# A change to a kernel

A Trainium2 kernel in raw Bass. Each change is traced through the code before it is run; then its result is given, and at the end why.

## The inputs

From the reference program:

~~~python
D_MODEL = 1024
BATCH = 1
SEQ = 256
DEPTH = 2
N_HEADS = 16
HEAD_DIM = D_MODEL // N_HEADS
D_FF = 4 * D_MODEL
N_A_LAYERS = DEPTH // 2
N_B_LAYERS = DEPTH - N_A_LAYERS
MOBA_BLOCK = 256
MOBA_TOPK = 3
MOBA_Q_CHUNK = 16
FOX_Q_BLOCK = 128
RMS_EPS = 1e-6
NEG_INF = -1e30
DEPTH_2 = 1
EXPAND = 2
D_MIX = EXPAND * D_MODEL
D_SSD = D_MIX // 2
D_MLA = D_MIX - D_SSD
SSD_HEAD_DIM = 64
SSD_HEADS = D_SSD // SSD_HEAD_DIM
SSD_GROUPS = 2
SSD_HPG = SSD_HEADS // SSD_GROUPS
SSD_STATE = 128
CONV_WIDTH = 4
CHUNK = 128
MLA_HEADS = 8
QK_NOPE = 64
QK_ROPE = 32
QK_DIM = QK_NOPE + QK_ROPE
V_HEAD = D_MLA // MLA_HEADS
Q_LORA = 384
KV_LORA = 256
ROPE_THETA = 10000.0
Q_BLOCK = 128
D_FF_2 = 2816
N_MOD = 9
EPS = 1e-6
D_CONV = D_SSD + 2 * SSD_GROUPS * SSD_STATE
IN_WIDTHS = (D_SSD, D_SSD, SSD_GROUPS * SSD_STATE, SSD_GROUPS * SSD_STATE,
             SSD_HEADS, Q_LORA, KV_LORA, QK_ROPE)
D_IN_PROJ = sum(IN_WIDTHS)
IN_SPLITS = tuple(int(v) for v in np.cumsum(IN_WIDTHS)[:-1])
def setup_inputs(seed=0):
    out = dict(first_inputs(seed))
    for name, value in second_inputs(seed + 1).items():
        if name != "x":
            out[name + "_2"] = value
    return out
def setup_inputs(seed=0):
    import zlib
    import numpy as np
    out = dict(_drawn_inputs(seed))
    spreads = {}
    factors = {'attn_norm': 8.0,
     'kv_norm': 8.0,
     'mlp_norm': 3.275,
     'final_norm': 2.708,
     'conv_b_2': 7.442,
     'd_skip_2': 7.442,
     'ssd_norm_w_2': 3.302,
     'q_norm_w_2': 8.0,
     'kv_norm_w_2': 3.142,
     'mla_norm_w_2': 3.257,
     'norm_ffn2_2': 3.438}
    for name, (base, spread) in spreads.items():
        noise = np.random.default_rng([zlib.crc32(name.encode()), seed]).standard_normal(out[name].shape)
        drawn = base * np.exp(spread * noise) if base else spread * noise
        out[name] = __import__('jax').numpy.asarray(drawn.astype(out[name].dtype))
    for name, factor in factors.items():
        out[name] = (out[name] * factor).astype(out[name].dtype)
    return out
~~~

## The kernel

This version passes the check below. Parts that the changes do not touch are left out, as marked.

~~~python
from contextlib import ExitStack
import numpy as np
import concourse.bass as bass
from concourse import mybir
ALU = mybir.AluOpType
ACT = mybir.ActivationFunctionType
AX_X = mybir.AxisListType.X
F32 = mybir.dt.float32
F32R = mybir.dt.float32r
I32 = mybir.dt.int32
U32 = mybir.dt.uint32
P = 128
S = 256
TT = S // P
D = 1024
CT = D // P
H = 16
DH = D // H
# ... lines 19 to 29 left out
SEG = S + P
Z0, XBC0, TAIL0 = 0, D, 2560
TAILW = 16 + QL + KVL + ROPE
DT0, CQ0, CKV0, KR0 = 0, 16, 16 + QL, 16 + QL + KVL
# ... lines 34 to 48 stand in the diff
U_TAIL = U_FFN1 + N_FFN
U_Z = U_TAIL + 4
U_UQ = U_Z + 4
U_UKV = U_UQ + 2
U_XBC = U_UKV + 2
U_OUT = U_XBC + 6
U_FFN2 = U_OUT + 8
U_END = U_FFN2 + N_FFN
# ... lines 57 to 59 left out
MLP_BODY = 3
FFN_BODY = 2
STAGES = ["attn0", "o0", "mlp0", "kv", "q", "o1", "mlp1", "ffn1", "mix", "lat", "mla", "ssd", "ffn2"]
PAIRS = {s: 3 if s == "lat" else 4 for s in STAGES}
PAIR0 = {s: sum(PAIRS[r] for r in STAGES[:i]) for i, s in enumerate(STAGES)}
# ... lines 65 to 68 left out
TBANK = [4, 6, 5, 7]
ROWS_A = [("attn_norm", 16), ("mlp_norm", 16), ("kv_norm", 8), ("norm_ffn1_2", 8), ("norm_mix_2", 8),
          ("norm_ffn2_2", 8), ("ssd_norm_w_2", 8), ("mla_norm_w_2", 8), ("q_norm_w_2", 3), ("kv_norm_w_2", 2),
          ("c_2", 8), ("conv_b_2", 12)]
ROWS_B = [("b_ada_2", 72), ("conv_w_2", 48)]
COL_A = {n: sum(k for _, k in ROWS_A[:i]) for i, (n, _) in enumerate(ROWS_A)}
COL_B = {n: sum(k for _, k in ROWS_B[:i]) for i, (n, _) in enumerate(ROWS_B)}
NA = sum(k for _, k in ROWS_A)
NB = sum(k for _, k in ROWS_B)
# ... lines 78 to 81 left out
def build(nc, t_in, out):
    g = t_in
    with ExitStack() as ctx:
# ... lines 85 to 89 left out
        whi = sb("whi", [P, RING, UNIT], F32R)
        wlo = sb("wlo", [P, RING, UNIT], F32R)
        x = sb("x", [P, TT, D])
        xn = sb("xn", [P, TT, D])
        ah = sb("ah", [P, CT, S], F32R)
        al = sb("al", [P, CT, S], F32R)
        bh = sb("bh", [P, CT, S], F32R)
        bl = sb("bl", [P, CT, S], F32R)
        hh = sb("hh", [P, MLP_BODY, 2, S], F32R)
        hl = sb("hl", [P, MLP_BODY, 2, S], F32R)
# ... lines 100 to 103 left out
        ident = sb("ident", [P, P])
# ... lines 105 to 107 left out
        cum = sb("cum", [P, S])
        vA = sb("vA", [P, NA])
        vB = sb("vB", [P, NB])
# ... lines 111 to 125 left out
        sm = sb("sm", [P, 8, TT * H])
        rowh = sb("rowh", [P, S], F32R)
        rowl = sb("rowl", [P, S], F32R)
        rowf = sb("rowf", [P, S])
        trig = sb("trig", [P, 4, 2 * TT * 16])
        posi = sb("posi", [P, TT], I32)
        ps = ctx.enter_context(nc.psum_tensor("ps", [P, 8, 512], F32))
# ... lines 133 to 139 left out
        qx = st[:, 0:4096].rearrange("p (h n) -> p h n", h=H)
        vt = st[:, 4096:6144].rearrange("p (t n) -> p t n", t=TT)
        kx = st[:, 6144:10240].rearrange("p (h n) -> p h n", h=H)
        aslot = st[:, 6144:6144 + ADA_RING * D].rearrange("p (b n) -> p b n", b=ADA_RING)
        aacc = st[:, 6144 + ADA_RING * D:6144 + (ADA_RING + 1) * D]
        rows = aacc.rearrange("p (j n) -> p j n", j=CT)
# ... lines 146 to 161 left out
        rB = gB[:, 0:S]
        rdiag = wflat[:, 1024:1024 + S].rearrange("p (t n) -> p t n", t=TT)
# ... lines 164 to 172 left out
        w_used = sem("w_used")
# ... lines 174 to 177 left out
        rrow_ps = sem("rrow_ps")
# ... lines 179 to 182 left out
        rows_T = sem("rows_T")
        vecs = sem("vecs")
# ... lines 185 to 190 left out
        in_hi = sem("in_hi")
        in_ready = sem("in_ready")
        dstep = sem("dstep")
        astep = sem("astep")
        pstep = sem("pstep")
        qk_copied = sem("qk_copied")
        tok_copied = sem("tok_copied")
        scored = sem("scored")
        krow_done = sem("krow_done")
# ... lines 200 to 205 left out
        f_copied = sem("f_copied")
        maxed = sem("maxed")
        exped = sem("exped")
# ... lines 209 to 225 left out
        f_done = sem("f_done")
# ... lines 227 to 230 left out
        lf_done = sem("lf_done")
        crow_ps = sem("crow_ps")
# ... lines 233 to 237 left out
        tok_copied2 = sem("tok_copied2")
# ... lines 239 to 276 left out
        qkv = tiles(g["moba_w_qkv"][0])
        foxq = tiles(g["fox_w_q"][0])
        wo = [tiles(g["w_o"][l]) for l in range(2)]
        wkv = tiles(g["w_kv"])
# ... lines 281 to 288 left out
        def slot(n):
            return n % RING
        def w_view(buf, s, kn, n):
            return buf[:, s, 0:kn * n].rearrange("p (c n) -> p c n", c=kn)
        def bank(b, n=512):
# ... lines 294 to 310 stand in the diff
            return dst[0:DH, 4 * quad + 1:4 * quad + 4:2]
        def unit_size(n):
            if U_TAIL <= n < U_Z:
                return 2 * TAILW
            if U_UQ <= n < U_XBC:
                return 768 if n == U_UQ + 1 else 2 * 768
# ... lines 317 to 319 left out
        def _(sp):
            for t in range(TT):
                sp.dma_start(x[:, t], g["x"][0, t * P:(t + 1) * P, :]).then_inc(x_landed, 16)
            def load(n, s, src, land=None):
# ... lines 324 to 326 left out
                sp.dma_start(w_view(raw, s, kn, w), src).then_inc(w_landed[s], 16)
            def a_units(n0, w, col0, count):
                for u in range(count):
                    load(n0 + u, slot(n0 + u), w[:, :, col0 + u * AW:col0 + (u + 1) * AW])
            def d_units(n0, w, k0, count, cols):
                for u in range(count):
                    load(n0 + u, slot(n0 + u), w[:, k0 + 2 * u:k0 + 2 * u + 2, cols])
# ... lines 334 to 356 left out
            def ffn_step(n0, k, i, j):
                gate_w, up_w, down_w = ffn[k]
                n = n0 + 2 + 3 * j
                col = i * (FFN_BODY * AW) + (j + 1) * AW
# ... lines 361 to 374 stand in the diff
            d_units(U_TAIL, win, 0, 4, slice(TAIL0, TAIL0 + TAILW))
            d_units(U_Z, win, 0, 4, slice(Z0, Z0 + D))
            load(U_UQ, slot(U_UQ), uq[:, 0:2, :])
            load(U_UQ + 1, slot(U_UQ + 1), uq[:, 2:3, :])
# ... lines 379 to 391 left out
        def _(pool):
            G = nc.gpsimd
            n = [0]
            def link(ins):
                n[0] += 1
                ins.then_inc(pstep, 1)
                pool.wait_ge(pstep, n[0])
# ... lines 399 to 402 left out
            G.tensor_copy(identr[:], ident[:]).then_inc(ident_done, 1)
# ... lines 404 to 419 left out
            for h in range(H):
                slope = float(np.float32(2.0 ** (-8.0 * (h + 1) / H)))
                G.tensor_scalar(kx[one, h], kx[one, h], slope * DH ** 0.5, None, ALU.mult).then_inc(krow_done, 1)
# ... lines 423 to 440 left out
        def _(act):
            A = nc.scalar
            done = [0]
            def split(n, s, size=UNIT):
                act.wait_ge(w_landed[s], landed(n, s))
                if not isinstance(n, int) or n >= RING:
                    act.wait_ge(w_used, used(n))
                A.activation(whi[:, s, 0:size], raw[:, s, 0:size], ACT.Copy).then_inc(w_hi, 1)
# ... lines 449 to 458 left out
            def splits(upto):
                while done[0] <= upto:
                    split(done[0], slot(done[0]), unit_size(done[0]))
                    done[0] += 1
# ... lines 463 to 469 left out
            def gained(stage_name, dst, gain, shift=None, npairs=4, bank_of=TBANK, ntiles=CT, first=0):
                for j in range(first, npairs):
                    act.wait_ge(tr_done, TR0[stage_name] + j + 1)
                    if stage_name == "q":
                        act.wait_ge(in_ready, PAIR0["kv"] + j + 1)
# ... lines 475 to 482 left out
                    ins.then_inc(in_hi, 1)
            def scale_rows(idx):
                act.wait_ge(r_ready, idx + 1)
                A.activation(xn[:, 1], x[:, 1], ACT.Copy, scale=newt[:, 2, 1:2]).then_inc(xn1_done, 1)
            def gate_copy(k, factor):
                act.wait_ge(gate_ps, k + 1)
                A.activation(gB[:, 0:512], bank(5), ACT.Copy, scale=factor)
# ... lines 490 to 497 stand in the diff
                    act.wait_ge(p_tr, hg - 1)
                b = h % 2
                A.activation(pb[:, b, 0:P], src(b)[:, 0:P], ACT.Exp, bias=nmx[:, b, 0:1], scale=scale,
                             accum_out=rs[:, 0, h:h + 1])
                A.activation(pb[:, b, P:SEG], src(b)[:, P:SEG], ACT.Exp, bias=nmx[:, b, 1:2], scale=scale,
                             accum_out=rs[:, 1, h:h + 1]).then_inc(exped, 1)
            def p_copy(hg, h):
                act.wait_ge(p_tr, hg + 1)
                if h >= 2:
                    act.wait_ge(pv_done, hg - 1)
                A.activation(pt[:, h % 2], bank(2 + h % 2, SEG), ACT.Copy).then_inc(p_copied, 1)
            def heads(h0, count, src, scale):
                for h in range(count):
                    head_exp(h0 + h, h, src, scale)
# ... lines 512 to 526 stand in the diff
                A.activation(dst, banks(b0, dst.shape[1]), ACT.Copy, scale=newt[:, 2, 0:1]).then_inc(tok_copied, 1)
            def chunk(cs, used_units, b, silu, buf):
                cs1 = cs + 1
                act.wait_ge(w_used, used_units)
# ... lines 531 to 533 left out
                if silu:
                    A.activation(hr, bank(b), ACT.Silu).then_inc(gated, 1)
                    act.wait_ge(h_sq, cs1)
                    A.activation(hh[:, buf].rearrange("p c n -> p (c n)"), hs, ACT.Copy).then_inc(h_hi, 1)
                else:
                    A.activation(hr, bank(b), ACT.Relu).then_inc(gated, 1)
                    act.wait_ge(gated, cs1)
                    A.activation(hh[:, buf].rearrange("p c n -> p (c n)"), hr, ACT.Square).then_inc(h_hi, 1)
# ... lines 542 to 567 left out
            col = lambda tab, cols, name, off=0: (lambda c: tab[:, cols[name] + off + c:cols[name] + off + c + 1])
            def load_rows(tbl, names, row0):
                for name, k in names:
# ... lines 571 to 575 left out
                    act.dma_start(rows[row0[name]:row0[name] + k, tbl, :], src).then_inc(landed_, 16)
# ... lines 577 to 582 left out
            act.wait_ge(vecs, 1)
# ... lines 584 to 596 left out
            act.dma_start(nB[:], bass.AP(g["final_norm"].tensor, 0, [[0, P], [1, D]])).then_inc(nb_landed, 16)
            splits(6)
            act.wait_ge(vecs, 2)
# ... lines 600 to 626 stand in the diff
            mlp(U_MLP1, CHUNK0["mlp1"])
            splits(U_FFN1 + 1)
            square(4)
# ... lines 630 to 641 left out
            act.wait_ge(w_used, TOK_END[2])
            A.activation(tail[:, 0], banks(0, TAILW), ACT.Copy).then_inc(tail_act, 1)
# ... lines 644 to 651 left out
            A.activation(sm[:, 2], sm[:, 1], ACT.Exp).then_inc(sp_exp, 1)
            A.activation(aexp[:], hb[:, 2], ACT.Exp).then_inc(al_exp, 1)
            act.wait_ge(sp_one, 2)
            A.activation(sm[:, 4], sm[:, 3], ACT.Ln).then_inc(sp_ln, 1)
# ... lines 656 to 658 left out
            for t in range(TT):
                act.wait_ge(w_used, TOK_END[3])
# ... lines 661 to 665 left out
            act.wait_ge(w_used, U_UKV)
            A.activation(qtok[:, 0], banks(4, 768), ACT.Copy).then_inc(mq_tok, 1)
            for half in range(2):
                act.wait_ge(w_used, U_UKV + 1 + half)
# ... lines 670 to 672 left out
                A.activation(vm[:, 0].rearrange("p (h n) -> p h n", h=HM)[:, 4 * half:4 * half + 4],
                             src[:, :, NOPE:192], ACT.Copy).then_inc(mq_tok, 1)
            splits(U_XBC + 1)
            for u in range(6):
# ... lines 677 to 679 left out
                for q in range(2):
                    c = 2 * u + q
                    ins = A.activation(conv_buf(u)[:, q], ps[:, u % 3, q * S:(q + 1) * S], ACT.Identity,
                                       scale=conv_w(3, c), bias=vA[:, COL_A["conv_b_2"] + c:COL_A["conv_b_2"] + c + 1])
# ... lines 684 to 686 left out
                dst = xsT[:, 2 * u:2 * u + 2] if u < 4 else bc[:, 2 * (u - 4):2 * (u - 4) + 2]
# ... lines 688 to 727 left out
        def _(dve):
# ... lines 729 to 731 left out
            def link(ins):
                n[0] += 1
                ins.then_inc(dstep, 1)
                dve.wait_ge(dstep, n[0])
            def split(u, s, size=UNIT):
# ... lines 737 to 740 left out
                V.tensor_tensor(wlo[:, s, 0:size], raw[:, s, 0:size], whi[:, s, 0:size].bitcast(F32),
                                ALU.subtract).then_inc(w_lo, 1)
            def splits(upto):
                while done[0] <= upto:
                    split(done[0], slot(done[0]), unit_size(done[0]))
                    done[0] += 1
# ... lines 747 to 763 left out
            def norm_row(j, k):
                dve.wait_ge(sq_done, 2 * j + 2)
                r = rstd(2, D, r_ready)
# ... lines 767 to 775 stand in the diff
                V.tensor_scalar(xn[:, 0], x[:, 0], r[:, 0:1], None, ALU.mult).then_inc(xn_done, 1)
            def flat(a):
                return a.rearrange("p c n -> p (c n)")
            def gained(stage_name, hi, lo, gain, shift=None, npairs=4, bank_of=TBANK, ntiles=CT, first=0):
                for j in range(first, npairs):
                    dve.wait_ge(in_hi, PAIR0[stage_name] + j + 1)
                    for q in range(min(2, ntiles - 2 * j)):
# ... lines 783 to 787 left out
                        else:
                            if j >= 2 and q == 0:
                                dve.wait_ge(in_ready, PAIR0[stage_name] + j - 1)
                            ins = V.tensor_scalar(tmp2[:, j % 2, q * S:(q + 1) * S], src, gain(c), shift(c),
                                                  ALU.mult, ALU.add)
                    if shift is not None:
                        link(ins)
                        ins = V.tensor_tensor(flat(lo[:, 2 * j:2 * j + 2]), tmp2[:, j % 2],
                                              flat(hi[:, 2 * j:2 * j + 2]).bitcast(F32), ALU.subtract)
# ... lines 797 to 806 stand in the diff
                ins.then_inc(qk_copied, 1)
            def tok_copy(idx, b0, dst):
                dve.wait_ge(w_used, TOK_END[idx])
                V.tensor_scalar(dst, banks(b0 + 2, dst.shape[1]), newt[:, 2, 1:2], None, ALU.mult).then_inc(tok_copied2, 1)
            def head_max(hg, h, src, scale):
                b = h % 2
                V.reduce_max(mx[:, b, 0:1], src[:, 0:P], AX_X)
                link(V.reduce_max(mx[:, b, 1:2], src[:, P:SEG], AX_X))
                if h >= 2:
                    dve.wait_ge(exped, hg - 1)
                V.tensor_scalar(nmx[:, b], mx[:, b], -scale, None, ALU.mult).then_inc(maxed, 1)
            def o_half(hg, count, half):
                dve.wait_ge(exped, hg)
                hs_ = slice(half * count // 2, (half + 1) * count // 2)
                link(V.reciprocal(rinv[:, :, hs_], rs[:, :, hs_]))
                dve.wait_ge(pv_done, hg)
                w = D // count
                for t in range(TT):
                    V.tensor_tensor(xn[:, t, half * 512:half * 512 + 512].rearrange("p (h n) -> p h n", n=w),
# ... lines 826 to 833 stand in the diff
                    w = pb[:, h % 2]
# ... lines 835 to 849 stand in the diff
                    head_max(h0 + h, h, bank(h % 2, SEG), scale)
                    if h == count // 2 + 2:
                        o_half(h0 + count // 2, count, 0)
                o_half(h0 + count, count, 1)
            def residual_wait(idx, t):
                if t == 0:
                    dve.wait_ge(half_done, idx + 1)
                else:
                    dve.wait_ge(w_used, RES_END[idx])
            def residual(idx):
                for t in range(TT):
                    residual_wait(idx, t)
                    for v, done_ in ((0, x_half), (1, x_ready)):
                        xv = x[:, t, v * 512:v * 512 + 512]
                        V.tensor_tensor(xv, xv, bank(2 * t + v), ALU.add).then_inc(done_, 1)
# ... lines 865 to 886 left out
            def chunk(cs, b, silu, buf):
# ... lines 888 to 890 left out
                if silu:
                    V.tensor_tensor(hs, hr, bank(b + 1), ALU.mult).then_inc(h_sq, 1)
# ... lines 893 to 941 left out
            def ada_out(b0, count):
                w0 = COL_B["b_ada_2"] + CT * b0
                dve.wait_ge(a_red, b0 + count)
                V.tensor_tensor(modT[:].rearrange("p k n -> p (k n)")[:, CT * b0:CT * (b0 + count)],
                                     ps[:, 7, CT * b0:CT * (b0 + count)], vB[:, w0:w0 + CT * count], ALU.add).then_inc(a_out, 1)
# ... lines 947 to 958 left out
            def log1p(k):
                dve.wait_ge(sp_exp, k)
                V.tensor_scalar(sm[:, 3], sm[:, 2], 1.0, None, ALU.add).then_inc(sp_one, 1)
# ... lines 962 to 967 left out
            def rows_lo(k):
                dve.wait_ge(crow_hi, k)
                V.tensor_tensor(rowl[0:H], rowf[0:H], rowh[0:H].bitcast(F32), ALU.subtract).then_inc(crow_done, 1)
# ... lines 971 to 974 left out
            na = COL_A["mlp_norm"]
            dve.wait_ge(rows_T, 1)
            V.tensor_copy(vA[:, 0:na], bank(1, na)).then_inc(vecs, 1)
            dve.wait_ge(vecs, 1)
            gained("attn0", ah, al, gcol("attn_norm"), npairs=2)
            splits(0)
            gained("attn0", ah, al, gcol("attn_norm"), first=2)
# ... lines 982 to 1037 stand in the diff
            norm_sq(3, 1)
            mlp(U_MLP1, CHUNK0["mlp1"], ADA0, ADA1)
            for k, normw in enumerate(("norm_ffn1_2", "norm_mix_2", "norm_ffn2_2")):
                modulation(k, normw)
            gate_diag(0)
            splits(U_FFN1 + 1)
# ... lines 1044 to 1081 left out
            dve.wait_ge(w_used, TOK_END[2])
# ... lines 1083 to 1214 left out
        def _(pe):
            T = nc.tensor
            def unit_wait(n):
                if isinstance(n, int):
                    pe.wait_ge(w_lo, n + 1)
                else:
                    pe.wait_ge(w_lo, n[1] * 6 + (n[0] + 1))
            def a_unit(n, s, b, xh, xl, stage_name=None):
                unit_wait(n)
                wh, wl = w_view(whi, s, CT, AW), w_view(wlo, s, CT, AW)
                for m in range(AW // P):
                    o = ps[:, b, m * S:(m + 1) * S]
                    for c in range(CT):
                        if stage_name and m == 0 and c % 2 == 0:
                            pe.wait_ge(in_ready, PAIR0[stage_name] + c // 2 + 1)
                        wmh, wml = wh[:, c, m * P:(m + 1) * P], wl[:, c, m * P:(m + 1) * P]
                        T.matmul(o, wmh, xh[:, c], start=(c == 0), stop=False)
# ... lines 1232 to 1237 stand in the diff
                for t in range(TT):
                    tt = slice(t * P, (t + 1) * P)
                    for k in range(2):
                        for a_, w_, end in ((xh, wh, False), (xh, wl, False), (xl, wh, k == 1)):
# ... lines 1242 to 1244 left out
                    ins.then_inc(half_done if t == 0 else w_used, 1)
            def d_unit(n, s, b0, kn, width, xh, xl, c0, first, last, stage_name=None):
                unit_wait(n)
                wh, wl = w_view(whi, s, kn, width), w_view(wlo, s, kn, width)
                for k in range(kn):
                    c = c0 + k
                    if stage_name and c % 2 == 0:
                        pe.wait_ge(in_ready, PAIR0[stage_name] + c // 2 + 1)
                    for t in range(TT):
                        tt = slice(t * P, (t + 1) * P)
                        outs = [(ps[:, b0 + 2 * t + v // 512, 0:min(512, width - v)], v, min(v + 512, width))
                                for v in range(0, width, 512)]
                        for o, v, e in outs:
                            T.matmul(o, xh[:, c, tt], wh[:, k, v:e], start=(first and k == 0), stop=False)
                        for o, v, e in outs:
                            T.matmul(o, xh[:, c, tt], wl[:, k, v:e], start=False, stop=False)
                        for o, v, e in outs:
                            ins = T.matmul(o, xl[:, c, tt], wh[:, k, v:e], start=False, stop=(last and k == kn - 1))
                ins.then_inc(w_used, 1)
            def d_units(n0, count, b0, xh, xl, stage_name=None, width=D, start=True):
                for u in range(count):
                    d_unit(n0 + u, slot(n0 + u), b0, 2, width, xh, xl, 2 * u, start and u == 0, u == count - 1,
                           stage_name)
            def transposes(src, ready, bank_of=TBANK, ntiles=CT, before=None):
                for t in range(TT):
                    if isinstance(ready[t], tuple):
                        pe.wait_ge(*ready[t])
                    for c in range(ntiles):
# ... lines 1273 to 1276 left out
                        o = ps[:, bank_of[c // 2], (c % 2) * S + t * P:(c % 2) * S + (t + 1) * P]
                        ins = T.transpose(o, src[:, t, c * P:(c + 1) * P], ident[:])
                        if t == TT - 1 and (c % 2 == 1 or c == ntiles - 1):
                            ins.then_inc(tr_done, 1)
# ... lines 1281 to 1289 stand in the diff
                transposes(xn, [(xn_done, n), (xn1_done, n)], before=before)
            def heads(h0, count, score, vals, w):
                def weights_T(h):
                    pe.wait_ge(exped, h0 + h + 1)
                    if h >= 2:
                        pe.wait_ge(p_copied, h0 + h - 1)
                    for k in range(3):
                        ins = T.transpose(ps[:, 2 + h % 2, k * P:(k + 1) * P], pb[:, h % 2, k * P:(k + 1) * P], ident[:])
                    ins.then_inc(p_tr, 1)
                def values(h):
                    pe.wait_ge(p_copied, h0 + h + 1)
# ... lines 1301 to 1306 left out
                    T.matmul(ps[:, 6 + half, cols], pth[:, S:SEG], v[1], start=False, stop=True).then_inc(pv_done, 1)
                for h in range(2):
                    score(h).then_inc(scored, 1)
                for h in range(count):
                    weights_T(h)
                    if h + 2 < count:
                        score(h + 2).then_inc(scored, 1)
# ... lines 1314 to 1341 stand in the diff
            def pair_score(h):
                o = bank(h % 2, SEG)
                q, k = qx[0:DH + 1, h], kx[0:DH + 1, h]
                T.matmul(o[:, 0:P], q[:, 0:P], k[:, 0:P], start=True, stop=False)
                T.matmul(o[:, 0:P], identr[:], maskq[:], start=False, stop=True)
                T.matmul(o[:, P:SEG], q[:, P:S], k, start=True, stop=False)
                return T.matmul(o[:, S:SEG], identr[:], maskq[:], start=False, stop=True)
# ... lines 1349 to 1361 left out
            def gate_rows(k, b):
                pe.wait_ge(diag_done, k + 1)
                for q in range(2):
                    ins = T.matmul(bank(b[q]), cum[:, P:S],
                                   diag[:, 4 * q:4 * q + 4].rearrange("p c n -> p (c n)"), start=True, stop=True)
# ... lines 1367 to 1373 stand in the diff
                def up_(n, s, cs, b, name=None):
                    if not isinstance(cs, int) or cs - c0 >= MLP_BODY:
                        pe.wait_ge(gated, cs - (MLP_BODY - 1))
                    a_unit(n, s, b, ah, al, name)
# ... lines 1378 to 1397 left out
            def swiglu(n0, c0, stage_name):
# ... lines 1399 to 1416 left out
                last_d_unit(n0 + N_FFN - 1, slot(n0 + N_FFN - 1), hh[:, 0], hl[:, 0], 0)
            pe.wait_ge(ident_done, 1)
            pe.wait_ge(gain_landed, 16)
# ... lines 1420 to 1442 stand in the diff
            raw_T(2, {6: (a_out, 1)})
            pe.wait_ge(wf_done, 1)
            for c in range(CT):
                if c % 2 == 0:
                    pe.wait_ge(in_ready, PAIR0["kv"] + c // 2 + 1)
                o = ps[0:H, 3, 0:S]
                T.matmul(o, wfh[:, c], ah[:, c], start=(c == 0), stop=False)
# ... lines 1450 to 1480 stand in the diff
            gate_rows(0, (5, 7))
            norm_T(5, {4: (gate_done, 1)})
            swiglu(U_FFN1, CHUNK0["ffn1"], "ffn1")
            norm_T(6)
            d_units(U_TAIL, 4, 0, ah, al, "mix", width=TAILW)
# ... lines 1486 to 1490 left out
            pe.wait_ge(in_ready, PAIR0["lat"] + 3)
# ... lines 1492 to 1599 left out
~~~

## The check

Each version is built for the chip and then run in the instruction-level simulator with its race detector on. The run must end, and the outputs must be finite and agree with the reference within bounds. A version can fail by a data race, a semaphore race, a deadlock, NaN or inf, wrong values, a read of memory that it has not written, or a refusal by the build. The simulator fills memory that was never written with NaN and refuses most reads of bytes that still belong to an earlier tile.

## Change 1, to the kernel above

~~~diff
--- before.py
+++ after.py
@@ -34,15 +34,16 @@
 UNIT = 2048
 AW = UNIT // CT
 RING = 3
-U_QK = 0
-U_V = U_QK + 2 * D // AW
-U_WO0 = U_V + 4
+U_ATT0 = 0
+U_V = 3
+U_WO0 = U_ATT0 + 12
 U_MLP0 = U_WO0 + 4
+QK_POS = [0, 1, 2, 7, 8, 9, 10, 11]
+QK_BANK = [0, 1, 2, 6, 7, 6, 7, 6]
+WOVEN = 10
 N_MLP = 2 * F1 // AW
-U_K = U_MLP0 + N_MLP
-U_VS = U_K + D // AW
-U_Q = U_VS + 4
-U_WO1 = U_Q + D // AW
+U_ATT1 = U_MLP0 + N_MLP
+U_WO1 = U_ATT1 + 12
 U_MLP1 = U_WO1 + 4
 U_FFN1 = U_MLP1 + N_MLP
 N_FFN = 3 * F2 // AW
@@ -294,17 +295,14 @@
             return ps[:, b, 0:n]
         def banks(b, n):
             return ps[:].rearrange("p b n -> p (b n)")[:, 512 * b:512 * b + n]
-        QK_UNITS = [*range(U_QK, U_V), *range(U_K, U_VS), *range(U_Q, U_WO1)]
-        TOK_END = [U_WO0, U_Q, U_Z, U_UQ]
-        RES_END = [U_MLP0, U_K, U_MLP1, U_FFN1, U_TAIL, U_FFN2, U_END]
+        TOK_END = [U_ATT0 + U_V + 4, U_ATT1 + U_V + 4, U_Z, U_UQ]
+        RES_END = [U_MLP0, U_ATT1, U_MLP1, U_FFN1, U_TAIL, U_FFN2, U_END]
         def up_end(n0, i, j, per, body):
             first = n0 + (1 if per == 2 else 2)
             later = n0 + per * j + (0 if per == 2 else 1)
             return (first if j == 0 else later) if isinstance(i, int) else i * (per * body) + later
-        def qk_bank(m):
-            return 4 + m % 3 if m < 8 else m % 2
         def qk_half(m, odd):
-            return ps[DH * odd:DH * odd + DH, qk_bank(m)].rearrange("p (c n) -> p c n", c=2)
+            return ps[DH * odd:DH * odd + DH, QK_BANK[m]].rearrange("p (c n) -> p c n", c=2)
         def even_heads(dst, quad):
             return dst[0:DH, 4 * quad:4 * quad + 3:2]
         def odd_heads(dst, quad):
@@ -361,14 +359,16 @@
                 load(i * (3 * FFN_BODY) + (n), slot(n), gate_w[:, :, bass.ds(col, AW)])
                 load(i * (3 * FFN_BODY) + (n + 1), slot(n + 1), up_w[:, :, bass.ds(col, AW)])
                 load(i * (3 * FFN_BODY) + (n + 2), slot(n + 2), down_w[:, bass.ds(i * (2 * FFN_BODY) + 2 * j, 2), :])
-            a_units(U_QK, qkv, 0, 3)
-            a_units(U_QK + 3, qkv, 3 * AW, 5)
-            d_units(U_V, qkv, 0, 4, slice(2 * D, 3 * D))
+            def attention(n0, wq, wk, k0, wv, v0):
+                for m, u in enumerate(QK_POS):
+                    if u == U_V + 4:
+                        d_units(n0 + U_V, wv, 0, 4, slice(v0, v0 + D))
+                    w, col = (wq, 0) if m % 2 else (wk, k0)
+                    a_units(n0 + u, w, col + (m // 2) * AW, 1)
+            attention(U_ATT0, qkv, qkv, D, qkv, 2 * D)
             d_units(U_WO0, wo[0], 0, 4, slice(0, D))
             mlp(U_MLP0, 0)
-            a_units(U_K, wkv, 0, 4)
-            d_units(U_VS, wkv, 0, 4, slice(D, 2 * D))
-            a_units(U_Q, foxq, 0, 4)
+            attention(U_ATT1, foxq, wkv, 0, wkv, D)
             d_units(U_WO1, wo[1], 0, 4, slice(0, D))
             mlp(U_MLP1, 1)
             swiglu(U_FFN1, 0)
@@ -490,8 +490,7 @@
                 A.activation(gB[:, 512:D], bank(7), ACT.Copy, scale=factor).then_inc(gate_done, 1)
             def plain(h0, j, dst):
                 act.wait_ge(pv_done, h0 + 4 * (j + 1))
-                A.activation(dst[:, 2 * j:2 * j + 2].rearrange("p c n -> p (c n)"), bank(TBANK[j]),
-                             ACT.Copy).then_inc(in_hi, 1)
+                A.activation(dst.rearrange("p c n -> p (c n)"), bank(4 + j % 2), ACT.Copy).then_inc(in_hi, 1)
             def head_exp(hg, h, src, scale):
                 act.wait_ge(maxed, hg + 1)
                 if h >= 2:
@@ -512,15 +511,22 @@
                     if h:
                         p_copy(h0 + h - 1, h - 1)
                 p_copy(h0 + count - 1, count - 1)
-            def block_heads(h0):
+            def block_heads(n0, h0, att):
+                def p_exp(h):
+                    head_exp(h0 + h, h, lambda b: bank(b, SEG), DH ** -0.5)
+                splits(n0 + U_V + 5)
+                p_exp(0)
+                p_exp(1)
+                tok_copy(att, 4, vt[:, 0])
                 for h in range(H):
-                    head_exp(h0 + h, h, lambda b: bank(b, SEG), DH ** -0.5)
-                    if h:
-                        p_copy(h0 + h - 1, h - 1)
-                    if h >= 6 and h % 4 == 2:
-                        plain(h0, h // 4 - 1, ah)
-                p_copy(h0 + H - 1, H - 1)
-                plain(h0, 3, ah)
+                    p_copy(h0 + h, h)
+                    if h % 2 == 0 and h <= WOVEN:
+                        splits(n0 + U_V + 6 + h // 2)
+                    if h + 2 < H:
+                        p_exp(h + 2)
+                    if h >= 5 and h % 4 == 1:
+                        plain(h0, h // 4 - 1, hh[:, h // 4 - 1])
+                plain(h0, 3, ah[:, 6:8])
             def tok_copy(idx, b0, dst):
                 act.wait_ge(w_used, TOK_END[idx])
                 act.wait_ge(r_ready, idx + 1)
@@ -600,27 +606,21 @@
             A.activation(cact[:], vA[:, COL_A["c_2"]:COL_A["c_2"] + CT], ACT.Silu).then_inc(cact_done, 1)
             act.wait_ge(small_landed, 16 * (5 + TT))
             A.activation(wfh[:], wf[:], ACT.Copy).then_inc(wf_hi, 1)
-            splits(U_WO0 + 1)
-            tok_copy(0, 0, vt[:, 0])
-            splits(U_WO0 + 2)
-            block_heads(0)
+            block_heads(U_ATT0, 0, 0)
             splits(U_MLP0 + 1)
             gained("mlp0", ah, col(vA, COL_A, "mlp_norm"))
             square(1)
             mlp(U_MLP0, 0)
-            splits(U_K + 1)
+            splits(U_ATT1 + 1)
             gained("kv", ah, col(vA, COL_A, "kv_norm"))
             square(2)
             gained("q", bh, col(vA, COL_A, "attn_norm", CT))
-            splits(U_K + 3)
+            splits(U_ATT1 + 3)
             act.wait_ge(sp_in, 1)
             A.activation(sm[:, 2], sm[:, 1], ACT.Exp).then_inc(sp_exp, 1)
             act.wait_ge(sp_one, 1)
             A.activation(sm[:, 4], sm[:, 3], ACT.Ln).then_inc(sp_ln, 1)
-            splits(U_Q + 1)
-            tok_copy(1, 4, vt[:, 0])
-            splits(U_WO1 + 2)
-            block_heads(H)
+            block_heads(U_ATT1, H, 1)
             splits(U_MLP1 + 1)
             gained("mlp1", ah, col(vA, COL_A, "mlp_norm", CT))
             square(3)
@@ -767,9 +767,9 @@
                 for t in range(TT):
                     ins = V.tensor_scalar(rdiag[:, t], ident[:], r[:, t:t + 1], None, ALU.mult)
                 ins.then_inc(rdiag_done, 1)
-            def r_row(k, b):
+            def r_row(k):
                 dve.wait_ge(rrow_ps, k + 1)
-                link(V.tensor_copy(rB, bank(b, S)))
+                link(V.tensor_copy(rB, ps[:, 3, S:2 * S]))
             def norm(j):
                 dve.wait_ge(sq_done, 2 * j + 2)
                 r = rstd(2, D, r_ready)
@@ -797,10 +797,10 @@
                     ins.then_inc(in_ready, 1)
             def plain(stage_name, j, hi, lo):
                 dve.wait_ge(in_hi, PAIR0[stage_name] + j + 1)
-                V.tensor_tensor(flat(lo[:, 2 * j:2 * j + 2]), bank(TBANK[j]),
-                                flat(hi[:, 2 * j:2 * j + 2]).bitcast(F32), ALU.subtract).then_inc(in_ready, 1)
-            def qk_copy(m, dst, quad):
-                dve.wait_ge(w_used, QK_UNITS[m] + 1)
+                V.tensor_tensor(flat(lo), bank(4 + j % 2), flat(hi).bitcast(F32), ALU.subtract).then_inc(in_ready, 1)
+            def qk_copy(n0, m):
+                dve.wait_ge(w_used, n0 + QK_POS[m] + 1)
+                dst, quad = (qx if m % 2 else kx), m // 2
                 for odd, heads_ in ((0, even_heads), (1, odd_heads)):
                     r = rB[DH * odd:DH * odd + DH].unsqueeze(1).to_broadcast([DH, 2, S])
                     ins = V.tensor_tensor(heads_(dst, quad), qk_half(m, odd), r, ALU.mult)
@@ -826,8 +826,11 @@
                                     bank(4 + 2 * t + half).rearrange("p (h n) -> p h n", n=w),
                                     rinv[:, t, hs_].unsqueeze(2).to_broadcast([P, count // 2, w]),
                                     ALU.mult).then_inc(o_ready, 1)
-            def block_heads(h0, stage_name):
+            def block_heads(n0, h0, att, stage_name):
                 scale = DH ** -0.5
+                def p_max(h):
+                    dve.wait_ge(scored, h0 + h + 1)
+                    head_max(h0 + h, h, bank(h % 2, SEG), scale)
                 def normalise(h):
                     dve.wait_ge(exped, h0 + h + 1)
                     link(V.reciprocal(rinv[:, :, h:h + 1], rs[:, :, h:h + 1]))
@@ -835,15 +838,25 @@
                     V.tensor_scalar(w[:, 0:P], w[:, 0:P], rinv[:, 0, h:h + 1], None, ALU.mult)
                     V.tensor_scalar(w[:, P:SEG], w[:, P:SEG], rinv[:, 1, h:h + 1], None,
                                     ALU.mult).then_inc(p_normed, 1)
+                splits(n0 + U_V + 5)
+                p_max(0)
+                p_max(1)
+                normalise(0)
+                tok_copy(att, 4, vt[:, 1])
                 for h in range(H):
-                    dve.wait_ge(scored, h0 + h + 1)
-                    head_max(h0 + h, h, bank(h % 2, SEG), scale)
-                    if h:
-                        normalise(h - 1)
-                    if h >= 7 and h % 4 == 3:
-                        plain(stage_name, h // 4 - 1, ah, al)
-                normalise(H - 1)
-                plain(stage_name, 3, ah, al)
+                    if h < WOVEN:
+                        normalise(h + 1)
+                    if h % 2 == 0 and h <= WOVEN:
+                        splits(n0 + U_V + 6 + h // 2)
+                    if h % 2 == 1 and h < WOVEN:
+                        qk_copy(n0, 3 + h // 2)
+                    if h + 2 < H:
+                        p_max(h + 2)
+                    if WOVEN <= h < H - 1:
+                        normalise(h + 1)
+                    if h >= 5 and h % 4 == 1:
+                        plain(stage_name, h // 4 - 1, hh[:, h // 4 - 1], hl[:, h // 4 - 1])
+                plain(stage_name, 3, ah[:, 6:8], al[:, 6:8])
             def heads(h0, count, scale):
                 for h in range(count):
                     dve.wait_ge(scored, h0 + h + 1)
@@ -982,56 +995,49 @@
             splits(2)
             dve.wait_ge(ident_done, 1)
             norm_row(0, 0)
-            r_row(0, 7)
-            qk_copy(0, qx, 0)
+            r_row(0)
+            qk_copy(U_ATT0, 0)
             splits(3)
             dve.wait_ge(rows_T, 2)
-            V.tensor_copy(vA[:, na:NA], ps[:, 0, na:NA])
-            V.tensor_copy(vB[:], ps[:, 0, P:P + NB]).then_inc(vecs, 1)
+            V.tensor_copy(vA[:, na:NA], ps[:, 3, na:NA])
+            V.tensor_copy(vB[:], ps[:, 3, P:P + NB]).then_inc(vecs, 1)
             dve.wait_ge(vecs, 2)
-            for m in range(1, 8):
-                qk_copy(m, qx if m < 4 else kx, m % 4)
-                splits(m + 3)
+            qk_copy(U_ATT0, 1)
+            splits(4)
+            qk_copy(U_ATT0, 2)
+            splits(6)
             dve.wait_ge(wf_hi, 1)
             V.tensor_tensor(wfl[:], wf[:], wfh[:].bitcast(F32), ALU.subtract).then_inc(wf_done, 1)
-            splits(U_WO0 + 1)
-            tok_copy(0, 0, vt[:, 1])
-            splits(U_WO0 + 2)
             dve.wait_ge(const, 1)
-            block_heads(0, "o0")
+            block_heads(U_ATT0, 0, 0, "o0")
             splits(U_MLP0 + 1)
             residual(0)
             gained("mlp0", ah, al, gcol("mlp_norm"))
             norm_sq(1, 0)
             mlp(U_MLP0, 0, 0, ADA0)
-            splits(U_K + 1)
+            splits(U_ATT1 + 1)
             scaled_residual_halves(1, 0)
             gained("kv", ah, al, gcol("kv_norm"))
             norm_row(2, 1)
             gained("q", bh, bl, gcol("attn_norm", CT))
-            splits(U_K + 2)
-            r_row(1, 2)
+            splits(U_ATT1 + 2)
+            r_row(1)
             dve.wait_ge(f_ps, 1)
             V.tensor_tensor(rowf[0:H], ps[0:H, 3, 0:S], rB[0:H], ALU.mult).then_inc(f_copied, 1)
-            qk_copy(8, kx, 0)
-            splits(U_K + 3)
+            qk_copy(U_ATT1, 0)
+            splits(U_ATT1 + 3)
             dve.wait_ge(f_done, 1)
             link(V.tensor_tensor(by_t(sm[:, 0]), by_t(bank(3, TT * H)), hb[:, 0:1].to_broadcast([P, TT, H]), ALU.add))
             V.scalar_tensor_tensor(sm[:, 1], sm[:, 0], -1.0, sm[:, 0], ALU.mult, ALU.min).then_inc(sp_in, 1)
             log1p(1)
             V.scalar_tensor_tensor(sm[:, 5], sm[:, 0], 0.0, sm[:, 4], ALU.min, ALU.subtract).then_inc(lf_done, 1)
-            for m in range(1, 4):
-                qk_copy(8 + m, kx, m)
-                splits(U_K + m + 3)
+            for m in range(1, 3):
+                qk_copy(U_ATT1, m)
+                splits(U_ATT1 + m + 3)
+            splits(U_ATT1 + 6)
             dve.wait_ge(crow_ps, 1)
             V.tensor_scalar(rowf[0:H], ps[0:H, 3, 0:S], -(DH ** 0.5), None, ALU.mult).then_inc(row_f, 1)
-            splits(U_Q + 1)
-            tok_copy(1, 4, vt[:, 1])
-            for m in range(4):
-                splits(U_Q + m + 2)
-                qk_copy(12 + m, qx, m)
-            splits(U_WO1 + 2)
-            block_heads(H, "o1")
+            block_heads(U_ATT1, H, 1, "o1")
             splits(U_MLP1 + 1)
             residual(2)
             gained("mlp1", ah, al, gcol("mlp_norm", CT))
@@ -1232,6 +1238,17 @@
                         T.matmul(o, wmh, xl[:, c], start=False, stop=False)
                         ins = T.matmul(o, wml, xh[:, c], start=False, stop=(c == CT - 1))
                 ins.then_inc(w_used, 1)
+            def half_unit(n, s, b, xh, xl, m, stage_name=None):
+                unit_wait(n)
+                wh, wl = w_view(whi, s, CT, AW), w_view(wlo, s, CT, AW)
+                o = ps[:, b, m * S:(m + 1) * S]
+                for c in range(CT):
+                    wmh, wml = wh[:, c, m * P:(m + 1) * P], wl[:, c, m * P:(m + 1) * P]
+                    T.matmul(o, wmh, xh[:, c], start=(c == 0), stop=False)
+                    T.matmul(o, wmh, xl[:, c], start=False, stop=False)
+                    ins = T.matmul(o, wml, xh[:, c], start=False, stop=(c == CT - 1))
+                if m == AW // P - 1:
+                    ins.then_inc(w_used, 1)
             def last_d_unit(n, s, xh, xl, c0):
                 unit_wait(n)
                 wh, wl = w_view(whi, s, 2, D), w_view(wlo, s, 2, D)
@@ -1281,9 +1298,9 @@
             def raw_T(j, before=None):
                 transposes(x, [{0: (x_half, TT * (j - 1) + t + 1), 4: (x_ready, 2 * (j - 1) + t + 1)}
                                for t in range(TT)], before=before)
-            def r_rows(k, b):
+            def r_rows(k):
                 pe.wait_ge(rdiag_done, k + 1)
-                T.matmul(bank(b, S), cum[:, P:S], rdiag.rearrange("p t n -> p (t n)"), start=True,
+                T.matmul(ps[:, 3, S:2 * S], cum[:, P:S], rdiag.rearrange("p t n -> p (t n)"), start=True,
                          stop=True).then_inc(rrow_ps, 1)
             def norm_T(j, before=None):
                 n = {5: 1, 6: 2, 7: 3}[j]
@@ -1314,28 +1331,54 @@
                     if h:
                         values(h - 1)
                 values(count - 1)
-            def block_heads(h0, score, bank_free):
+            def block_heads(n0, h0, att, stage_name, qh, ql):
+                def score(h):
+                    if h >= 2:
+                        pe.wait_ge(exped, h0 + h - 1)
+                    if h % 4 == 0:
+                        pe.wait_ge(qk_copied, 8 * att + h // 2 + 2)
+                    pair_score(h).then_inc(scored, 1)
                 def weights_T(h):
                     pe.wait_ge(p_normed, h0 + h + 1)
                     if h >= 2:
                         pe.wait_ge(p_copied, h0 + h - 1)
+                    elif h == 0:
+                        pe.wait_ge(qk_copied, 8 * att + 3)
                     for k in range(3):
                         ins = T.transpose(ps[:, 2 + h % 2, k * P:(k + 1) * P], pb[:, h % 2, k * P:(k + 1) * P], ident[:])
                     ins.then_inc(p_tr, 1)
                 def values(h):
                     pe.wait_ge(p_copied, h0 + h + 1)
-                    c, r = h // 2, slice(DH * (h % 2), DH * (h % 2) + DH)
-                    o = ps[r, TBANK[c // 2], (c % 2) * S:(c % 2) * S + S]
+                    if h >= 8 and h % 4 == 0:
+                        pe.wait_ge(in_ready, PAIR0[stage_name] + h // 4 - 1)
+                    r = slice(DH * (h % 2), DH * (h % 2) + DH)
+                    c = (h % 4) // 2
+                    o = ps[r, 4 + (h // 4) % 2, c * S:(c + 1) * S]
                     pth, v = pt[:, h % 2], [vt[:, t, h * DH:(h + 1) * DH] for t in range(TT)]
                     T.matmul(o, v[0], pth[:, 0:S], start=True, stop=False)
                     T.matmul(o[:, P:S], v[1], pth[:, S:SEG], start=False, stop=True).then_inc(pv_done, 1)
-                for h in range(2):
-                    score(h).then_inc(scored, 1)
+                def fill(h):
+                    m = 3 + h // 2
+                    if h == 0:
+                        pe.wait_ge(tok_copied, att + 1)
+                        pe.wait_ge(tok_copied2, att + 1)
+                    if m >= 5 and h % 2 == 0:
+                        pe.wait_ge(qk_copied, 8 * att + m - 1)
+                    n = n0 + QK_POS[m]
+                    xh, xl = (qh, ql) if m % 2 else (ah, al)
+                    half_unit(n, slot(n), QK_BANK[m], xh, xl, h % 2)
+                score(0)
+                score(1)
+                d_unit(n0 + U_V + 3, slot(n0 + U_V + 3), 4, 2, D, ah, al, 6, False, True)
                 for h in range(H):
-                    if h + 2 < H:
-                        pe.wait_ge(bank_free, h0 + h + 1)
-                        score(h + 2).then_inc(scored, 1)
-                    weights_T(h)
+                    if h < WOVEN:
+                        weights_T(h)
+                        fill(h)
+                        score(h + 2)
+                    else:
+                        if h + 2 < H:
+                            score(h + 2)
+                        weights_T(h)
                     if h:
                         values(h - 1)
                 values(H - 1)
@@ -1367,7 +1410,8 @@
                 ins.then_inc(gate_ps, 1)
             def wo_units(n0, stage_name):
                 for u in range(3):
-                    d_unit(n0 + u, slot(n0 + u), 0, 2, D, ah, al, 2 * u, u == 0, False, stage_name)
+                    pe.wait_ge(in_ready, PAIR0[stage_name] + u + 1)
+                    d_unit(n0 + u, slot(n0 + u), 0, 2, D, hh[:, u], hl[:, u], 0, u == 0, False)
                 pe.wait_ge(in_ready, PAIR0[stage_name] + 4)
                 last_d_unit(n0 + 3, slot(n0 + 3), ah, al, 6)
             def mlp(n0, c0, stage_name, b0, nb):
@@ -1420,23 +1464,19 @@
             na = COL_A["mlp_norm"]
             T.transpose(ps[:, 1, 0:na], rows[0:na, 0, :], ident[0:na, 0:na]).then_inc(rows_T, 1)
             transposes(x, [(x_landed, 16 * TT)] * TT)
-            for m in range(8):
+            for m in range(3):
                 if m == 2:
                     pe.wait_ge(const, 1)
-                    r_rows(0, 7)
+                    r_rows(0)
                     pe.wait_ge(rows_landed, 16 * (len(ROWS_A) + len(ROWS_B) - 1))
-                    T.transpose(ps[:, 0, 0:NA], rows[0:NA, 0, :], ident[0:NA, 0:NA])
-                    T.transpose(ps[:, 0, P:P + NB], rows[0:NB, 1, :], ident[0:NB, 0:NB]).then_inc(rows_T, 1)
-                if m >= 3:
-                    pe.wait_ge(qk_copied, m - 2)
-                a_unit(U_QK + m, slot(U_QK + m), qk_bank(m), ah, al, "attn0" if m == 0 else None)
+                    T.transpose(ps[:, 3, 0:NA], rows[0:NA, 0, :], ident[0:NA, 0:NA])
+                    T.transpose(ps[:, 3, P:P + NB], rows[0:NB, 1, :], ident[0:NB, 0:NB]).then_inc(rows_T, 1)
+                a_unit(U_ATT0 + m, slot(U_ATT0 + m), QK_BANK[m], ah, al, "attn0" if m == 0 else None)
+            for u in range(3):
+                d_unit(U_ATT0 + U_V + u, slot(U_ATT0 + U_V + u), 4, 2, D, ah, al, 2 * u, u == 0, False)
+            pe.wait_ge(krow_done, H)
             pe.wait_ge(vecs, 2)
-            d_units(U_V, 4, 0, ah, al)
-            pe.wait_ge(qk_copied, 8)
-            pe.wait_ge(tok_copied, 1)
-            pe.wait_ge(tok_copied2, 1)
-            pe.wait_ge(krow_done, H)
-            block_heads(0, pair_score, exped)
+            block_heads(U_ATT0, 0, 0, "o0", ah, al)
             wo_units(U_WO0, "o0")
             raw_T(1)
             mlp(U_MLP0, 0, "mlp0", 0, ADA0)
@@ -1450,31 +1490,23 @@
                 T.matmul(o, wfh[:, c], al[:, c], start=False, stop=False)
                 ins = T.matmul(o, wfl[:, c], ah[:, c], start=False, stop=(c == CT - 1))
             ins.then_inc(f_ps, 1)
-            for m in range(8, 12):
-                if m > 9:
-                    pe.wait_ge(qk_copied, m - 1)
-                a_unit(U_K + m - 8, slot(U_K + m - 8), qk_bank(m), ah, al)
-                if m == 8:
-                    r_rows(1, 2)
-                if m == 9:
-                    pe.wait_ge(f_copied, 1)
-                    for t in range(TT):
-                        ins = T.transpose(ps[:, 3, t * H:(t + 1) * H], rowf[0:H, t * P:(t + 1) * P], ident[0:H, 0:H])
-                    ins.then_inc(f_done, 1)
-            pe.wait_ge(lf_done, 1)
-            lf = sm[:, 5].rearrange("p (t h) -> p t h", t=TT)
-            T.matmul(ps[0:H, 3, 0:S], lf[:, 0], cum[:], start=True, stop=False)
-            T.matmul(ps[0:H, 3, P:S], lf[:, 1], cum[:, 0:P], start=False, stop=True).then_inc(crow_ps, 1)
-            pe.wait_ge(in_ready, PAIR0["q"] + 4)
-            d_units(U_VS, 4, 4, ah, al)
-            for m in range(12, 16):
-                pe.wait_ge(qk_copied, m - 1)
-                a_unit(U_Q + m - 12, slot(U_Q + m - 12), qk_bank(m), bh, bl)
-            pe.wait_ge(qk_copied, 16)
-            pe.wait_ge(tok_copied, 2)
-            pe.wait_ge(tok_copied2, 2)
+            a_unit(U_ATT1, slot(U_ATT1), QK_BANK[0], ah, al)
+            r_rows(1)
+            a_unit(U_ATT1 + 1, slot(U_ATT1 + 1), QK_BANK[1], bh, bl, "q")
+            pe.wait_ge(f_copied, 1)
+            for t in range(TT):
+                ins = T.transpose(ps[:, 3, t * H:(t + 1) * H], rowf[0:H, t * P:(t + 1) * P], ident[0:H, 0:H])
+            ins.then_inc(f_done, 1)
+            a_unit(U_ATT1 + 2, slot(U_ATT1 + 2), QK_BANK[2], ah, al)
+            for u in range(3):
+                if u == 2:
+                    pe.wait_ge(lf_done, 1)
+                    lf = sm[:, 5].rearrange("p (t h) -> p t h", t=TT)
+                    T.matmul(ps[0:H, 3, 0:S], lf[:, 0], cum[:], start=True, stop=False)
+                    T.matmul(ps[0:H, 3, P:S], lf[:, 1], cum[:, 0:P], start=False, stop=True).then_inc(crow_ps, 1)
+                d_unit(U_ATT1 + U_V + u, slot(U_ATT1 + U_V + u), 4, 2, D, ah, al, 2 * u, u == 0, False)
             pe.wait_ge(krow_landed, 16)
-            block_heads(H, pair_score, exped)
+            block_heads(U_ATT1, H, 1, "o1", bh, bl)
             wo_units(U_WO1, "o1")
             raw_T(3)
             mlp(U_MLP1, CHUNK0["mlp1"], "mlp1", ADA0, ADA1)
~~~

### Trace

1. Hunks in order.
- Constants: per layer 12 units; q/k units at `QK_POS`, v units 3..6; `QK_BANK` 0,1,2,6,7,6,7,6.
- `TOK_END` = n0+7; `qk_half` by `QK_BANK`.
- SP: `attention` loads 0,1,2, v 3..6, 7..11; even m is k, odd m is q.
- ACT `plain`: bank 4+j%2, free `dst`.
- ACT `block_heads`: splits and `tok_copy` woven in; `plain` writes `hh[:, 0..2]`, `ah[:, 6:8]`.
- ACT main: splits removed.
- DVE: `r_row` reads `ps[:, 3, S:2*S]`; `plain`, `qk_copy(n0, m)`; woven `block_heads`, `hl`.
- DVE main: vA/vB copied from bank 3; only m = 0..2 copied before the heads.
- PE: `half_unit`; `r_rows` into bank 3; new `score`, `weights_T`, `values` (banks 4/5), `fill` (banks 6/7); `wo_units` reads `hh`/`hl`; both layer prologues reordered.

2. Bank 3, layer 0. PE at m == 2 issues `r_rows(0)`, writing `ps[:, 3, S:2*S]` with `.then_inc(rrow_ps, 1)`, then `pe.wait_ge(rows_landed, ...)`, then `T.transpose(ps[:, 3, 0:NA], ...)` and `T.transpose(ps[:, 3, P:P + NB], ...)`. NA = 16+16+8·6+3+2+8+12 = 105, NB = 120: columns 0:105 on all 128 partitions and 128:248. DVE does `dve.wait_ge(rrow_ps, 1)` then `V.tensor_copy(rB, ps[:, 3, S:2 * S])`, columns 256:512, all partitions. Does anything order that read against the two transposes? PE's only wait between is `rows_landed`, incremented by ACT's DMAs in `load_rows`, with no dependence on DVE's `r_row`. DVE's read waits only on `rrow_ps`, fired before the transposes; `rows_T` 2 is waited later. Before the change the row sat in bank 7 and the transposes in bank 0. Columns are disjoint, but the Trainium skill, "PSUM — Partial Sum Buffer", states that a TensorE write and a VectorE read of one bank × quadrant collide even at different addresses, and that guards go by bank. Both sides are released by the same matmul's completion, so they are unordered on every schedule: a bank conflict.

3. Bank 3, layer 1. PE writes `ps[0:H, 3, 0:S]` (`f_ps`), `a_unit` into bank 0, then `r_rows(1)` into 256:512. DVE reads `r_row(1)` after `rrow_ps` 2, then 0:256, incrementing `f_copied`. PE's next bank-3 write follows `pe.wait_ge(f_copied, 1)`, and `link` completes `r_row` first. The `lf` matmuls follow `lf_done`, which follows the linked read of `bank(3, TT*H)`. `start=True` in `r_rows` clears bits only; the f group is finished. `weights_T(1)` writes bank 3 after `p_normed`, which DVE raises after its `crow_ps` read on its FIFO queue. Ordered.

4. Banks 0..2 in layer 0's prologue. Bank 1 held `ps[:, 1, 0:na]`, read by DVE with `dve.wait_ge(vecs, 1)` ahead of `gained`, so `in_ready` covers unit 1's write. The removed `qk_copied, m - 2` wait is not needed: three units, three banks. v units write 4..7 after a_unit 0's `in_ready` waits up to PAIR0+4, so the TBANK reads are over.

5. Bank 6/7 for `fill`. `fill(0)` waits `tok_copied2` ≥ att+1, DVE's read of `banks(6, 1024)`. m=3→6, 4→7, 5→6 waits `qk_copied` 4 (m=3 copied), 6→7 waits 5, 7→6 waits 6. `values(0)` writes bank 4 after `fill(0)`, which also waits `tok_copied`. `vt` is therefore written before `values` reads it.

6. Scores. `score(0)` waits `qk_copied` 2 (k0, q0); `score(4)` 4 (k1 m=2, q1 m=3); `score(8)` 6; `score(12)` 8. It overwrites bank 0 after m=0 is copied, `score(1)` bank 1 after m=1. `weights_T(0)` into bank 2 waits `qk_copied` 3. `score(h)` waits `exped` h-1, head h-2 read. `weights_T(1)` into bank 3 in layer 0 is behind `pe.wait_ge(vecs, 2)`.

7. Deadlock by hand, RING 3, split(n) taken to need `w_used` ≥ n-2 (`used` is left out). Prologue: DVE `splits(6)` needs `w_used` 4 (unit 3), PE needs `w_lo` 4, given. `splits(n0+8)` needs 6: unit 5 done before `score(0)`. ACT `tok_copy` needs 7: `d_unit` 6 follows `score(1)`. h=0: split 9 needs 7. h=1: `weights_T(1)` needs `normalise(1)` (h=0), `fill(1)` raises `w_used` to 8, DVE `qk_copy(3)` proceeds; `score(3)`, `p_max(3)`. h=2: split 10 needs 8; `score(4)` needs `qk_copied` 4, made at h=1. DVE `normalise(h+1)` needs `p_exp(h+1)`, issued after `p_copy(h-1)`. h=9: `fill(9)` gives 12, `qk_copy(7)`; `score(12)` at h=10 passes. h=10: split 14 needs 12. Pre-change `splits(U_WO0 + 2)` was also 14. No cycle appears.

8. `pb` reuse. `head_exp` waits `p_tr` hg-1 before overwriting `pb[:, b]`; `weights_T(h)` waits `p_normed`. `p_copy` waits `pv_done` hg-1: `p_copy(h)` needs `values(h-2)`, issued at PE trip h-1. Satisfied.

9. `plain` and banks 4/5. ACT `plain(0)` at h=5 waits `pv_done` 4 (`values(3)`, trip 4). DVE follows on `in_hi`, so ACT and DVE reads of bank 4 are serial. `values(8)` waits `in_ready` PAIR0+1, issued at DVE h=5, after `p_max(7)`; `values(12)` waits PAIR0+2 (h=9). `plain(2)` at h=13 reads bank 4 while `values(12..15)` use bank 5. Feature layout: quad j holds chunks 2j, 2j+1, matching `hh[:, u]` with c0=0.

10. `hh`/`hl` and `ah`. Shape `[P, 3, 2, S]` F32R, three slots for j = 0..2. Layer 1's earlier MLP reads ended before `pv_done` > H. The next MLP writes `hh` after `w_used` for later units. `ah[:, 6:8]` is written after `pv_done` 16, past `fill(9)`; `fill` reads `ah` intact throughout. `wo_units` writes banks 0..3 after all `p_copied`/`exped` waits through `values(15)`. Writing kx quads 2,3 late against `aslot` aliasing depends on lines left out.

11. Weighing. Counts, waits and aliasing in steps 3 to 10 close. The one fault is step 2: the vA/vB row transposes write bank 3 with nothing ordering them against DVE's `r_row(0)` read of the same bank, early in the run and on every schedule. The bytes are disjoint, so values survive if only addresses are compared; with bank conflicts counted, the forecast is a data race.

Verdict before the run: it fails with a data race (chance of passing: 27 in 100).

### Result

The version failed with a data race.

~~~text
PsumBankConflict: PSUM bank conflict (core 0): DVE READ(ps) and the earlier PE WRITE(ps) both use PSUM bank 3, partitions 0-31, and nothing orders them: the earlier instruction is PE instruction #116 and engine DVE is only synchronized with PE instructions through #114.
Prior Instruction I-4069 :  PE Matmult out=[dt.float32@ps_set+1664:[[4096, 128], [1, 120]]] in=[dt.float32@ident_set:[[128, 120], [1, 120]], dt.float32@stage_set+10368:[[11264, 120], [1, 128]]] start_tensor_calc=True stop_tensor_calc=True is_transpose=True tile_size=(128, 128) tile_position=(0, 0)  update:S[rows_T]++1
Current Instruction I-2038 : DVE TensorCopy wait:S[rrow_ps]>=1 out=[dt.float32@gB_set:[[1024, 128], [1, 256]]] in=[dt.float32@ps_set+1792:[[4096, 128], [1, 256]]]  update:S[dstep]++1
~~~

## Trying a fix

Step 2 found this fault. DVE's TensorCopy, I-2038, reads `ps_set+1792`, bank 3 from column 256, as `r_row(0)`; PE's I-4069 writes `+1664`, the 120 columns at P. PE #116 needs a wait on something DVE raises after that read. `qk_copied` 1 supplies it, because `qk_copy(U_ATT0, 0)` follows the linked copy.

~~~diff
--- before.py
+++ after.py
@@ -1469,4 +1469,5 @@
                     pe.wait_ge(const, 1)
                     r_rows(0)
+                    pe.wait_ge(qk_copied, 1)
                     pe.wait_ge(rows_landed, 16 * (len(ROWS_A) + len(ROWS_B) - 1))
                     T.transpose(ps[:, 3, 0:NA], rows[0:NA, 0, :], ident[0:NA, 0:NA])
~~~

The wait holds both row transposes until DVE has finished reading the row, and `vecs` 2 already guards bank 3 afterwards. No cycle arises: DVE needs only `rrow_ps` 1 and `w_used` 1, both raised by work PE issues before the wait, and DVE's wait for `rows_T` 2 comes later. Layer 1 is ordered by `f_copied` and `lf_done`. The remaining risk is a hidden fault, likely in left-out aliases of `st`, `gB` or `hh`. Chance of passing: 77 in 100.

The patched version passed the check.

The pass confirms that a wait between the row read and the transposes closes the conflict; it was not run on a chip. The patch cures the fault and keeps the packing in bank 3. It orders more than the fault needs: the transposes and unit 2 also wait for `qk_copy(U_ATT0, 0)`, which a semaphore raised on the `rB` copy would avoid. "DVE needs only" is false: `dve.wait_ge(ident_done, 1)` also precedes that copy. The remark on aliases guessed at left-out lines.

## Why change 1 failed

The deciding rule is in the Trainium skill, "PSUM — Partial Sum Buffer": two engines on one bank × quadrant need ordering even at disjoint columns. Before the change, separate banks, 7 for the row and 0 for the transposes, made a wait between them unnecessary.

By that page, an overlap in time on a chip raises `PSUM_COLLISION` and can put wrong values in `rB` (not run).

The trace in hindsight. Step 2 decided it, with the right pair, bank and rule; its NA = 105, NB = 120 and column ranges hold. Its phrase "Both sides are released by the same matmul's completion" does not: only DVE waits on that completion, while the transposes follow in PE program order behind the `rows_landed` wait.

Three steps rested on left-out lines: step 2 for the source of `rows_landed`, step 7 for `used(n)` taken as n-2, and step 10 for the `kx`/`aslot` aliasing. The patched version keeps that code and passed, so the simulator found no deadlock or race there; this settles nothing about the chip. The runs showed no second fault.

To carry over. When a change packs two results into one PSUM bank, list every read and write of that bank by TensorE, VectorE and ScalarE, and check that each pair from two different engines that shares a quadrant is ordered through semaphores. Disjoint columns in the same quadrant do not separate them.
